# A change to a kernel

A Trainium2 kernel in Tile. Each change is traced through the code before it is run; then its result is given, and at the end why.

## The inputs

From the reference program:

~~~python
D_MODEL = 1024
BATCH = 1
SEQ = 512
DEPTH = 2
CHUNK = 64
N_A = max(1, DEPTH // 2)
N_B = DEPTH - N_A
GDN_HEADS = 8
GDN_HEAD_DIM = 128
GDN_WIDTH = GDN_HEADS * GDN_HEAD_DIM
CONV_WIDTH = 4
SB_HEADS = 16
SB_HEAD_DIM = 64
SB_WIDTH = SB_HEADS * SB_HEAD_DIM
Q_BLOCK = 128
EPS = 1e-6
DEPTH_2 = 1
ATT_HEADS = 16
ATT_KV_HEADS = 2
ATT_HEAD_DIM = 64
WINDOW = 128
ROPE_DIM = ATT_HEAD_DIM // 4
ROPE_THETA = 500000.0
ML_HEADS = 8
ML_QK_DIM = 64
ML_V_DIM = 128
ML_CHUNK = 64
GATE_CAP = 15.0
PEER_HEADS = 8
PEER_KEY_DIM = 128
N_KEYS = 128
N_EXPERTS = N_KEYS * N_KEYS
PEER_TOPK = 16
PEER_TOKEN_BLOCK = 128
ATT_Q_W = ATT_HEADS * ATT_HEAD_DIM
ATT_KV_W = ATT_KV_HEADS * ATT_HEAD_DIM
ML_QK_W = ML_HEADS * ML_QK_DIM
ML_V_W = ML_HEADS * ML_V_DIM
IN_SPLITS = (ATT_Q_W, ATT_KV_W, ATT_KV_W, ML_QK_W, ML_QK_W, ML_V_W, ML_HEADS, ML_HEADS, ML_V_W, D_MODEL, D_MODEL)
IN_WIDTH = ATT_Q_W + 2 * ATT_KV_W + 2 * ML_QK_W + 2 * ML_V_W + 2 * ML_HEADS + 2 * D_MODEL
def setup_inputs(seed=0):
    out = dict(first_inputs(seed))
    for name, value in second_inputs(seed + 1).items():
        if name != "x":
            out[name + "_2"] = value
    return out
def setup_inputs(seed=0):
    import zlib
    import numpy as np
    out = dict(_drawn_inputs(seed))
    spreads = {}
    factors = {'norm_g': 3.134,
     'o_gain_a': 4.105,
     'kv_norm_g': 5.047,
     'b_ada_kv': 3.674,
     'k_gain': 8.0,
     'q_gain_b': 8.0,
     'ml_i_bias_2': 64.0,
     'q_norm_gain_2': 37.782,
     'k_norm_gain_2': 33.661,
     'attn_sinks_2': 64.0,
     'ml_out_norm_gain_2': 30.4,
     'norm1_gain_2': 2.878,
     'norm2_gain_2': 8.0}
    for name, (base, spread) in spreads.items():
        noise = np.random.default_rng([zlib.crc32(name.encode()), seed]).standard_normal(out[name].shape)
        drawn = base * np.exp(spread * noise) if base else spread * noise
        out[name] = __import__('jax').numpy.asarray(drawn.astype(out[name].dtype))
    for name, factor in factors.items():
        out[name] = (out[name] * factor).astype(out[name].dtype)
    return out
~~~

## The kernel

This version passes the check below. Parts that the changes do not touch are left out, as marked.

~~~python
# ... lines 1 to 5 stand in the diff
from concourse import mybir
from concourse._compat import with_exitstack
F32 = mybir.dt.float32
F32R = mybir.dt.float32r
I32 = mybir.dt.int32
U32 = mybir.dt.uint32
BF16 = mybir.dt.bfloat16
AF = mybir.ActivationFunctionType
ALU = mybir.AluOpType
AX = mybir.AxisListType
P = 128
T = 512
D = 1024
KC = D // P
NT = T // P
# ... lines 21 to 25 left out
class Net:
    def __init__(self, ctx, tc, a, dump=None):
        self.ctx, self.tc, self.nc, self.a = ctx, tc, tc.nc, a
        self._dump = dump
        self.const = ctx.enter_context(tc.tile_pool(name="const", bufs=1))
        self.xp = ctx.enter_context(tc.tile_pool(name="xp", bufs=1))
        self.psst = ExitStack()
        self.ps = self.psst.enter_context(tc.tile_pool(name="ps", bufs=2, space=bass.MemoryType.PSUM))
        self.uid = 0
        self.rms, self.spare = None, []
        self.wstack = ExitStack()
        ctx.callback(self.wstack.close)
        self.ring(2, 3, 2)
    def dump(self, name, ap):
        if self._dump and name in self._dump:
            self.nc.sync.dma_start(self._dump[name], ap)
    def ring(self, blocks, raw, split, part=KC):
# ... lines 43 to 46 left out
        self.ws = self.wstack.enter_context(self.tc.tile_pool(name=f"ws{self.uid}", bufs=split, side="right"))
    def pj(self):
        if self.spare:
            tag = self.spare.pop(0)
            if tag != "pj":
                return self.pg(tag)
        self.uid += 1
        return self.ps.tile([P, 512], F32, tag="pj", name=f"pj{self.uid}")
    def psum(self, stack, **bufs):
        self.uid += 1
        self.pp = stack.enter_context(self.tc.tile_pool(name=f"pp{self.uid}", bufs=1, space=bass.MemoryType.PSUM))
        self.pbufs = bufs
        self.tag = next(iter(bufs))
    def pg(self, tag=None):
        self.uid += 1
        tag = tag or self.tag
        return self.pp.tile([P, 512], F32, tag=tag, name=f"{tag}{self.uid}", bufs=self.pbufs[tag])
# ... lines 64 to 75 left out
    def split(self, h, l, src, ea=None, eb=None):
        nc = self.nc
        if ea is None:
            nc.scalar.activation(h, src, AF.Copy)
        else:
            ea.tensor_copy(h, src)
        return (eb or nc.vector).tensor_tensor(l, src, h.bitcast(F32), op=ALU.subtract)
    def mm3(self, out, lh, ll, rh, rl, start, stop):
        mm = self.nc.tensor.matmul
        mm(out, lh, rh, start=start, stop=False)
        mm(out, lh, rl, start=False, stop=False)
        mm(out, ll, rh, start=False, stop=stop)
    def colsum(self, out, sq, n, first=True, last=True):
        for i in range(NT):
            self.nc.tensor.matmul(out[:, i:i + 1], sq[:, i * P:(i + 1) * P], self.ones[:, :1], start=first and i == 0,
                                  stop=last, skip_group_check=True)
    def rsqrt(self, pool, src, shape, scale, name, bufs=None):
        nc = self.nc
        n = math.prod(shape)
        v = pool.tile([P, n], F32, tag=f"rv{n}", name=f"rv_{name}", **({} if bufs is None else {"bufs": bufs}))
        nc.vector.tensor_scalar(v, src, scale, EPS, op0=ALU.mult, op1=ALU.add)
        nc.gpsimd.tensor_tensor(v, v, self.mhalf[:, :n], op=ALU.pow)
        return v
    def rows_of(self, cols, psum=None):
        p = self.pg(psum)
        for i in range(NT):
            self.nc.tensor.transpose(p[:, i * P:(i + 1) * P], cols[:, i:i + 1].to_broadcast([P, P]), self.ident)
        return p
# ... lines 104 to 109 left out
        self.ident, self.ones, sel = self.load_const(const, ("id", "one", "sel"))
# ... lines 111 to 123 left out
        t = tp.tile([P, D], F32, tag="ada", name="c_tanh")
        nc.scalar.activation(t, c, AF.Tanh, scale=0.5)
# ... lines 126 to 128 left out
    def ada(self, pool, w, j, bias, out, off=False):
        nc = self.nc
        self.uid += 1
        raw = pool.tile([P, D], F32, tag="ada", name=f"ada{self.uid}")
        nc.sync.dma_start(raw, w[j])
        if not off:
            return lambda: nc.vector.tensor_tensor_reduce(raw, raw, self.c_rep, 1.0, bias, ALU.mult, ALU.add, out)
        def two():
            nc.gpsimd.tensor_tensor(raw, raw, self.c_rep, op=ALU.mult)
            nc.scalar.activation(raw, raw, AF.Copy, accum_out=out)
            nc.vector.tensor_tensor(out, out, bias, op=ALU.add)
        return two
    def rstd(self, pool, xT, name, psum=None):
        nc = self.nc
        v, self.rms = self.rms, None
        if v is None:
            sums = [None, None]
            for k in range(KC):
                sq = pool.tile([P, T], F32, tag="sq", name=f"sq_{name}{k}", bufs=KC if name == "l0" else 3)
                sums[k % 2] = self.square(xT[:, k], sq, sums[k % 2], nc.gpsimd if k % 2 else nc.vector)
            v = self.mean(sums, name)
        return self.rows_of(v, psum)
    def square(self, x, sq, before, eng):
        self.nc.scalar.activation(sq, x, AF.Square)
        if before is not None:
            eng.tensor_tensor(sq, sq, before, op=ALU.add)
        return sq
    def mean(self, sq, name):
        p = self.pj()
        for n, s in enumerate(sq):
            self.colsum(p, s, 1, n == 0, n == len(sq) - 1)
        return self.rsqrt(self.const, p[:, :NT], [NT], 1.0 / D, name)
    def modnorm(self, pool, xT, r, scale, shift, H, L, name, tag="n", bufs=None):
        for k in range(KC):
            self.modnorm_block(pool, xT, r, scale, shift, H, L, name, k, tag, bufs)
    def modnorm_block(self, pool, xT, r, scale, shift, H, L, name, k, tag="n", bufs=None):
        nc = self.nc
        n = pool.tile([P, T], F32, tag=tag, name=f"n_{name}{k}", **({} if bufs is None else {"bufs": bufs}))
        if shift is None:
            nc.vector.scalar_tensor_tensor(n, xT[:, k], scale[:, k:k + 1], r, op0=ALU.mult, op1=ALU.mult)
        else:
# ... lines 170 to 175 stand in the diff
        raws = []
        for j in range(n):
            raw = self.wr.tile([P, KC, P], F32, tag="raw", name=f"wr{self.uid}_{j}")
            nc.sync.dma_start(raw[:, ks], w[j0 + j][:, ks])
            raws.append(raw)
        parts = {}
        def at(k):
            f = k // self.part
            if f not in parts:
                fs = slice(max(f * self.part, ks.start), min((f + 1) * self.part, ks.stop))
                wh = self.ws.tile([P, self.blocks, self.part, P], F32R, tag="wh", name=f"wh{self.uid}")
                wl = self.ws.tile([P, self.blocks, self.part, P], F32R, tag="wl", name=f"wl{self.uid}")
                o = slice(fs.start - f * self.part, fs.stop - f * self.part)
                for j, raw in enumerate(raws):
                    self.split(wh[:, j, o], wl[:, j, o], raw[:, fs], eb=nc.gpsimd if self.uid % 9 else nc.vector)
                parts[f] = wh, wl
            wh, wl = parts[f]
# ... lines 193 to 198 stand in the diff
            at = self.wtile(w, j0 + g, n, ks)
            if self.part == KC:
                for k in range(ks.start, ks.stop):
                    at(k)
            for j in range(n):
                p = self.pj()
# ... lines 205 to 211 stand in the diff
            n = min(2, nblk - g)
            at = self.wtile(w, j0 + g, n)
            for i2 in range(0, NT, 2):
                p = self.pj()[:, :2 * n * P].rearrange("p (i c) -> p i c", i=2)
                for i in range(2):
                    tt = slice((i2 + i) * P, (i2 + i + 1) * P)
                    for k in range(KC):
                        self.mm3(p[:, i].rearrange("p (j c) -> p j c", j=n), H[:, k, tt], L[:, k, tt], *at(k), k == 0, k == KC - 1)
                cb(g, n, i2, p)
    def proj_small(self, w16, act, cb):
        H, L = act
        p = self.pg()
        for i in range(NT):
            for k in range(KC):
                self.mm3(p[:, i * 16:(i + 1) * 16], H[:, k, i * P:(i + 1) * P], L[:, k, i * P:(i + 1) * P],
# ... lines 227 to 232 stand in the diff
            src = x_in(j) if first else held.pop(j)
            out = x_out[:, j] if last else src
            if gate is None:
                nc.vector.tensor_tensor(out, src, p, op=ALU.add)
            else:
                nc.vector.scalar_tensor_tensor(out, p, gate[:, j:j + 1], src, op0=ALU.mult, op1=ALU.add)
            held[j] = out
# ... lines 240 to 246 stand in the diff
def _layout_cols(widths):
    o = 0
    for name, w in widths:
        COLS[name] = (o, w)
        o += w
    return o
_layout_cols([("norm_g", 16), ("b_ada", 48), ("kv_norm_g", 8), ("b_ada_kv", 16),
              ("conv_w", 96), ("o_gain", 1), ("k_gain", 1), ("q_gain", 1),
              ("norm1", 8), ("qn", 64), ("kn", 64), ("ml_gain", 8), ("norm2", 8),
              ("alog", 1), ("dtb", 1), ("mib", 1), ("mfb", 1), ("sink", 16), ("invf", 8)])
# ... lines 257 to 267 stand in the diff
        H_, DH = 8, 128
        self.mods = self.const.tile([P, 64], F32, name="mods")
        m = lambda o, n=8: self.mods[:, o:o + n]
# ... lines 271 to 277 stand in the diff
            ac = st.enter_context(tc.tile_pool(name="g_adac", bufs=1))
            hH = hp.tile([P, KC, T], F32R, tag="hH", name="hH")
            hL = hp.tile([P, KC, T], F32R, tag="hL", name="hL")
            act = (hH, hL)
            w = a["w_in_a"]
            rts = ExitStack()
            rt = rts.enter_context(tc.tile_pool(name="g_rt", bufs=1))
            with tc.tile_pool(name="g_t", bufs=2) as tmp, tc.tile_pool(name="g_ada0", bufs=self.A0) as ap0:
                xT = self.xtile("x0")
                self.ada_setup(ac, ap)
# ... lines 288 to 297 stand in the diff
                    if k % 2 == 0:
                        for cb, (p, raw) in first.items():
                            nc.sync.dma_start(raw[:, k:k + 2], w[cb][:, k:k + 2])
                        if k == 0:
                            nc.sync.dma_start(w16[0], a["w16_a"])
                            self.split(w16[1], w16[2], w16[0])
                    for j in (8 + k, k):
                        self.ada(ap0, a["w_ada"][0], j, self.col("b_ada", j, 1), self.mod0[:, j:j + 1], j in self.OFF)()
                    nc.vector.scalar_tensor_tensor(sc[:, k:k + 1], self.mod0[:, 8 + k:9 + k], 1.0, self.col("norm_g", k, 1),
                                                   op0=ALU.add, op1=ALU.mult)
                    self.modnorm_block(tmp, xT, r, sc, self.mod0[:, :8], hH, hL, "l0", k)
                    for cb, (p, raw) in first.items():
                        if k % 2 == 0:
                            parts[cb] = [tmp.tile([P, 2, P], F32R, tag=f"w0{s}", name=f"w0{s}{cb}_{k}", bufs=self.WB) for s in "hl"]
                            self.split(*parts[cb], raw[:, k:k + 2], eb=nc.gpsimd)
                        wh, wl = parts[cb]
# ... lines 314 to 320 stand in the diff
            pb, pa = pba[0:8], pba[32:40]
            G, beta, beg, kd, t1, t2, rm = (rt.tile([8, T], F32, name=f"r_{n}") for n in ("G", "beta", "beg", "kd", "t1", "t2", "rm"))
            dtb = self.col("dtb")[:8]
            nea = rw.tile([8, 1], F32, name="nea")
            nc.scalar.activation(nea, self.col("alog")[:8], AF.Exp)
            nc.scalar.activation(t1, pa, AF.Abs, bias=dtb)
            nc.scalar.activation(t1, t1, AF.Exp, scale=-1.0)
            nc.scalar.activation(t1, t1, AF.Ln, bias=1.0)
            nc.vector.tensor_scalar(t2, pa, dtb, 0.0, op0=ALU.add, op1=ALU.max)
# ... lines 330 to 336 left out
            nc.vector.tensor_tensor(kd.rearrange("p (n c) -> p n c", c=64), Gc[:, :, 63:64].to_broadcast([8, 8, 64]), Gc,
                                    op=ALU.subtract)
            nc.scalar.activation(kd, kd, AF.Exp)
            nc.scalar.activation(beta, pb, AF.Tanh, scale=0.5)
            nc.vector.tensor_scalar(beta, beta, 0.5, 0.5, op0=ALU.mult, op1=ALU.add)
            nc.vector.tensor_tensor(beg, beta, t2, op=ALU.mult)
            pc = self.pg("n")
            for q, rr in enumerate((G, beta, beg, kd)):
                for i in range(NT):
                    nc.tensor.transpose(pc[:, (q * NT + i) * 8:(q * NT + i + 1) * 8], rr[:, i * P:(i + 1) * P], self.ident[:8, :8])
            gcol = rw.tile([P, 4, NT, 8], F32, name="gcol")
            nc.vector.tensor_copy(gcol, pc[:, :4 * NT * 8].rearrange("p (q i h) -> p q i h", q=4, i=NT))
            rr = rw.tile([P, T], F32R, name="rr")
            nc.vector.memset(rr.bitcast(F32), 0.0)
            self.split(rr[0:8], rr[32:40], G)
            self.split(rr[64:72], rr[96:104], beta)
            rts.close()
            self.hs = st.enter_context(tc.tile_pool(name="g_hs", bufs=1))
            hd = st.enter_context(tc.tile_pool(name="g_hd", bufs=1))
# ... lines 356 to 361 left out
            def conv(cb, p):
                t = hd.tile([P, T], F32, tag="y", name=f"y{cb}", bufs=self.YB)
                cw = lambda j: cwh[:, j * 24 + cb:j * 24 + cb + 1]
                nc.scalar.activation(t, p, AF.Identity, scale=cw(3))
                for s in (1, 2, 3):
                    nc.vector.scalar_tensor_tensor(t[:, s:], p[:, :T - s], cw(3 - s), t[:, s:], op0=ALU.mult, op1=ALU.add)
                th = hd.tile([P, T], F32, tag="th", name=f"th{cb}", bufs=2)
                nc.scalar.activation(th, t, AF.Tanh)
                nc.vector.scalar_tensor_tensor(t, th, 1.0, t, op0=ALU.add, op1=ALU.mult)
                y[cb] = t
            def silu_z(cb, p):
                t = hd.tile([P, T], F32, tag="z", name=f"z{cb}", bufs=4)
                nc.scalar.activation(t, p, AF.Tanh, scale=0.5)
                nc.vector.scalar_tensor_tensor(t, t, 1.0, p, op0=ALU.add, op1=ALU.mult)
                y[24 + cb] = t
            late = [(w_, j0 + j, bias[:, j:j + 1], o[:, j:j + 1]) for w_, j0, n, bias, o in (
                (a["w_ada"][0], 16, 8, self.col("b_ada", 16, 8), self.mod0[:, 16:24]),
                (a["w_ada_kv"], 0, 16, self.col("b_ada_kv"), self.modk),
                (a["w_ada"][1], 0, 24, self.col("b_ada", 24, 24), self.mod1)) for j in range(n)]
            came = [self.ada(ap, *late.pop(0)) for _ in range(2)]
            owed = [0.0]
            def aside(ins):
                owed[0] += self.RATE
                if owed[0] < 1:
                    return
                owed[0] -= 1
                if came:
                    with tc.issue_after(ins.ins):
                        came.pop(0)()
# ... lines 391 to 430 stand in the diff
    def rep(self, j, rr):
# ... lines 432 to 445 stand in the diff
        sq = new("sq", [T], 2)
        pk = self.pg()
        for i in range(NT):
            nc.tensor.transpose(pk[:, i * P:(i + 1) * P], k[:, i * P:(i + 1) * P], self.ident)
        for i in range(NT):
            tt = slice(i * P, (i + 1) * P)
            nc.scalar.activation(sq[:, tt], pk[:, tt], AF.Square, accum_out=ss[:, i:i + 1])
        nc.vector.tensor_scalar(ss, ss, EPS, None, op0=ALU.add)
# ... lines 454 to 480 stand in the diff
                tt = slice((i2 + i) * P, (i2 + i + 1) * P)
                for j, x in enumerate((kb, q)):
# ... lines 483 to 511 stand in the diff
            if lv > 1:
                pW = self.pg()
                for i in range(NT):
                    nc.tensor.transpose(pW[:, i * P:(i + 1) * P], X[:, i], self.ident)
                XT = new(f"XT{v}", [NT, P])
                nc.scalar.copy(XT, v4(pW))
            pY = self.pg()
            for i in range(NT):
# ... lines 520 to 544 stand in the diff
            pr, qr = slice(b * 64, b * 64 + 64), slice(64 - b * 64, 128 - b * 64)
            R, pS = ps[:, b * 256:b * 256 + P], ps[:, b * 256 + P:b * 256 + 256]
            if S is not None:
# ... lines 548 to 553 stand in the diff
                if S is None:
                    nc.vector.tensor_copy(S2, pS)
# ... lines 556 to 563 stand in the diff
            nc.scalar.activation(u[:, i], o[:, i], AF.Square, accum_out=ss[:, i:i + 1])
        for _ in range(2):
            nc.vector.tensor_tensor(ss, ss, rq, op=ALU.mult)
# ... lines 567 to 572 stand in the diff
DH_SCALE = float(128 ** -0.5)
class Sb(Gdn):
    def headnorm(self, pool, name, gain, out, after=None, swap=None):
        nc = self.nc
        xs = {}
        def cb(g, n, i2, p):
            w = 2 * n
            x = pool.tile([P, T], F32, tag="nsq", name=f"nsq_{name}{g}_{i2}", bufs=3)[:, :w * 128]
            x = x.rearrange("p (i a b) -> p i a b", i=2, b=64)
            pv = p.rearrange("p i (a b) -> p i a b", b=64)
            nc.scalar.activation(x, pv, AF.Square)
            ss = pool.tile([P, 2, w], F32, tag=f"nss{w}", name=f"nss_{name}{g}_{i2}")
            nc.vector.tensor_reduce(ss, x, axis=AX.X, op=ALU.add)
            r = self.rsqrt(pool, ss.rearrange("p i a -> p (i a)"), [2 * w], 1.0 / 64, f"{name}{g}_{i2}")
            r = r.rearrange("p (i a) -> p i a", i=2).unsqueeze(3).to_broadcast([P, 2, w, 64])
            nc.vector.tensor_tensor(x, pv, r, op=ALU.mult)
            if after is not None:
                after(x, i2)
            xs[i2] = x
            if i2 < NT - 2:
                return
            for j in range(n):
                for which in (0, 1)[:1 if swap is None else 2]:
                    pT = self.pg(self.TT)
                    for t2 in range(0, NT, 2):
                        src = xs[t2][:, :, 2 * j:2 * j + 2]
                        if which:
                            sw = pool.tile([P, 2, 2, 64], F32, tag="nsw", name=f"nsw_{name}{g}_{t2}")
                            for e in range(2):
                                nc.gpsimd.tensor_copy(sw[:, :, e], src[:, :, 1 - e])
                            src = sw
                        for i in range(2):
                            t0 = (t2 + i) * P
                            nc.tensor.transpose(pT[:, t0:t0 + P], src[:, i].rearrange("p a b -> p (a b)"), self.ident)
                    nc.scalar.activation(swap if which else out(g + j), pT, AF.Copy, scale=gain)
        return cb
    def sb(self, x1):
        nc, tc, a = self.nc, self.tc, self.a
        with ExitStack() as st:
            self.ring(2, self.R1, *self.S1)
            self.psum(st, l=6)
            self.TT = "l"
            hp = st.enter_context(tc.tile_pool(name="s_h", bufs=1))
            kv = st.enter_context(tc.tile_pool(name="s_kv", bufs=1))
            wk = st.enter_context(tc.tile_pool(name="s_wk", bufs=2))
            big = lambda tag, name: hp.tile([P, KC, T], F32R, tag=tag, name=name)
            kH, kL, hH, hL = big("kH", "kH"), big("kL", "kL"), big("hH1", "hH1"), big("hL1", "hL1")
# ... lines 620 to 637 left out
            oH, oL = big("kH", "oH1"), big("kL", "oL1")
            z = {}
            def silu_z(j, p):
                t = z[j] = wk.tile([P, T], F32, tag="z1", name=f"z1_{j}", bufs=3)
                nc.vector.tensor_scalar(t, p, -80.0, None, op0=ALU.max)
                nc.scalar.activation(t, t, AF.Exp, scale=-1.0)
                nc.scalar.activation(t, t, AF.Ln, bias=1.0)
                nc.scalar.activation(t, t, AF.Exp, scale=-1.0)
                nc.vector.tensor_tensor(t, t, p, op=ALU.mult)
# ... lines 647 to 661 left out
    def sb_pair(self, wk, j, kT, qT, v, idr, sbm, nui, nones):
        nc = self.nc
        mm = nc.tensor.matmul
# ... lines 665 to 677 left out
        new = lambda tag, n, dt=F32, bufs=1: wk.tile([P, bank[n].shape[1]], dt, tag=tag, name=f"{tag}_{n}_{j}", bufs=bufs)
# ... lines 679 to 705 left out
class Second(Sb):
# ... lines 707 to 734 left out
    def rope(self, pool, cos, sin, gain, w):
        nc = self.nc
        def after(x, i2):
# ... lines 738 to 742 left out
            x1, x2 = x[:, :, :, 0:8], x[:, :, :, 8:16]
# ... lines 744 to 748 left out
    def window_pair(self, wk, j, qT, kTx, v, wmask, idr, aH, aL):
        nc = self.nc
        mm = nc.tensor.matmul
# ... lines 752 to 754 left out
        for t2 in range(0, NT, 2):
# ... lines 756 to 758 left out
            for e in range(2):
                L = self.pg("l").rearrange("p (i s) -> p i s", i=2)
# ... lines 761 to 802 left out
    def gate_rows(self, rows, rw, tmp, act):
# ... lines 804 to 822 left out
        nc.scalar.activation(t, t, AF.Exp, scale=-1.0)
# ... lines 824 to 842 left out
        bc = lambda ap: ap.unsqueeze(2).to_broadcast([8, 8, 64])
        nc.vector.tensor_tensor(ch(M), ch(M), bc(mp), op=ALU.max)
        wi, ws = row("wi"), row("ws")
        nc.vector.tensor_tensor(ch(wi), bc(mp), ch(M), op=ALU.subtract)
        nc.scalar.activation(wi, wi, AF.Exp)
        nc.vector.tensor_tensor(ch(ws), ch(av), bc(ml), op=ALU.subtract)
        nc.scalar.activation(ws, ws, AF.Exp)
        nc.vector.tensor_tensor(b, b, M, op=ALU.add)
        nc.scalar.activation(b, b, AF.Exp, scale=-2.0)
# ... lines 852 to 857 left out
        gcol = rw.tile([P, 3, NT, 8], F32, name="mcol")
        nc.vector.tensor_copy(gcol, pc[:, :3 * NT * 8].rearrange("p (q i h) -> p q i h", q=3, i=NT))
        rr = rw.tile([P, T], F32R, name="mrr")
# ... lines 861 to 867 left out
    def mlstm_pair(self, wk, j, qT, kT, mv, gcol, rr, selp, dcm, mo, hH, hL):
        nc = self.nc
        mm = nc.tensor.matmul
        v4 = lambda t: t.rearrange("p (i c) -> p i c", i=NT)
        new = lambda tag, shape, bufs=2: wk.tile([P] + shape, F32, tag=tag, name=f"{tag}_{j}", bufs=bufs)
# ... lines 873 to 884 left out
        kw = new("mkw", [NT, 2, 64])
# ... lines 886 to 903 left out
        at = lambda i, e: num[(2 * i + e) // 3][:, (2 * i + e) % 3]
# ... lines 905 to 948 left out
    def second(self, x):
        nc, tc, a = self.nc, self.tc, self.a
        w = a["w_in"]
        with ExitStack() as st:
            hp = st.enter_context(tc.tile_pool(name="c_h", bufs=1))
            ct = st.enter_context(tc.tile_pool(name="c_c", bufs=1))
            big = lambda tag, name, dt=F32R: hp.tile([P, KC, T], dt, tag=tag, name=name)
            hH, hL = big("hH2", "hH2"), big("hL2", "hL2")
# ... lines 957 to 960 left out
            rw = st.enter_context(tc.tile_pool(name="m_rw", bufs=1))
# ... lines 962 to 970 left out
            with ExitStack() as s1:
                self.TT = "t"
                self.psum(s1, l=3, x=1, t=1, pt=1)
                wk = s1.enter_context(tc.tile_pool(name="c_wk", bufs=2))
                c1 = s1.enter_context(tc.tile_pool(name="c_c1", bufs=1))
# ... lines 976 to 997 left out
                def gates(c0, out, todo, n):
                    def gate(j, p):
# ... lines 1000 to 1002 left out
                    if n:
                        j0 = todo[0]
# ... lines 1005 to 1007 left out
                for j2 in range(0, 8, 2):
# ... lines 1009 to 1012 left out
                    if j2 == 2:
                        gcol, rr, selp = self.gate_rows(mix, rw, c1, act)
# ... lines 1015 to 1017 left out
            with ExitStack() as s2:
# ... lines 1019 to 1021 left out
                wk = s2.enter_context(tc.tile_pool(name="m_wk", bufs=2))
# ... lines 1023 to 1033 left out
                    g[j] = gp.tile([P, T], F32, tag="gate", name=f"gate{j}")
# ... lines 1035 to 1058 left out
class Peer(Second):
    NH, K = 8, 16
# ... lines 1061 to 1066 left out
    def peer(self, x, out, dense, sparse):
        nc, tc, a = self.nc, self.tc, self.a
        NH, K = self.NH, self.K
# ... lines 1070 to 1072 left out
        with ExitStack() as st:
# ... lines 1074 to 1078 left out
            s1 = ExitStack()
# ... lines 1080 to 1090 left out
            qT = s1.enter_context(tc.tile_pool(name="p_q", bufs=1)).tile([P, NH, T], F32, name="pqT")
            with tc.tile_pool(name="p_t", bufs=2) as tmp:
# ... lines 1093 to 1105 left out
            wk = s1.enter_context(tc.tile_pool(name="p_wk", bufs=1))
# ... lines 1107 to 1109 left out
            def fill(share):
# ... lines 1111 to 1124 left out
            gate, d1, d2 = self.peer_pick(wk, i0, qT, keys, small)
# ... lines 1126 to 1133 left out
            G = []
            for i in dense:
                gate, d1, d2 = self.peer_pick(wk, i, qT, keys, small)
# ... lines 1137 to 1144 left out
            self.combine(st, x, dense, i0, G, out, wait)
# ... lines 1146 to 1153 left out
    def peer_pick(self, wk, i, qT, keys, small):
        nc = self.nc
        NH, K = self.NH, self.K
        new = lambda tag, shape, dt=F32, bufs=1: wk.tile([P] + shape, dt, tag=tag, name=f"{tag}_{i}", bufs=bufs)
        ts, ti = new("ts", [NH, 2, K], bufs=2), new("ti", [NH, 2, K], U32)
        for h4 in range(0, NH, 4):
            for p in range(2):
                pr = slice(p * 64, p * 64 + 64)
                ps = self.pg("s")
# ... lines 1163 to 1179 left out
        gate = new("gate", [NH, K], bufs=2)
# ... lines 1181 to 1183 left out
        nc.vector.tensor_reduce(sm, gate, axis=AX.X, op=ALU.add)
        nc.vector.reciprocal(sm, sm)
        nc.vector.tensor_tensor(gate, gate, sm.unsqueeze(2).to_broadcast([P, NH, K]), op=ALU.mult)
# ... lines 1187 to 1250 left out
        for _ in range(n):
# ... lines 1252 to 1272 left out
        return h, l, self.split(h, l, raw, eb=eb)
    def activations(self, j, N, eb):
        wh, wl, ins = self.table("down", j, eb)
        pa = self.pj()[:, :N]
        for k in range(KC):
            ks = slice(k * P, (k + 1) * P)
# ... lines 1279 to 1282 left out
    def combine(self, st, x, dense, i0, G, out, wait):
        nc, tc = self.nc, self.tc
        mm = nc.tensor.matmul
        JG, TG, ND = self.JG, self.TG, len(dense)
        N = ND * P
        wk = st.enter_context(tc.tile_pool(name="p_k", bufs=2))
        more = st.enter_context(tc.tile_pool(name="p_raw2", bufs=3, reuse_waits="tile"))
        banks = lambda name, bufs: st.enter_context(
            tc.tile_pool(name=name, bufs=bufs, space=bass.MemoryType.PSUM, reuse_waits="tile"))
# ... lines 1292 to 1302 left out
        done = 0
        rest = len(self.gs)
        v = lambda t: t.rearrange("p (z g t) -> p z g t", z=ND, t=TG)
        for j in range(P):
# ... lines 1307 to 1325 left out
            done = (j + 1) * rest // P
# ... lines 1327 to 1346 left out
    B = []
# ... lines 1348 to 1379 left out
    parts = [col(i["norm_g"]), col(i["b_ada"]), col(i["kv_norm_g"]), col(i["b_ada_kv"]),
             col(i["conv_w_a"][0]), col(i["o_gain_a"]), col(two(i["k_gain"])), col(two(i["q_gain_b"])),
             col(i["norm1_gain_2"]), row(i["q_norm_gain_2"]), row(i["k_norm_gain_2"]),
             col(i["ml_out_norm_gain_2"]), col(i["norm2_gain_2"]),
             short(i["a_log_a"]), short(i["dt_bias_a"]), short(i["ml_i_bias_2"]), short(i["ml_f_bias_2"]),
             row(i["attn_sinks_2"]), row(INV_FREQ)]
    return np.ascontiguousarray(np.concatenate(parts, axis=1))
# ... lines 1387 to 1399 left out
    A = {"consts": consts(), "cols": columns(i), "xT": np.ascontiguousarray(i["x"][0].T), "c": i["c"]}
# ... lines 1401 to 1404 left out
        A[n] = blocks(i[n][0])
# ... lines 1406 to 1409 left out
        A[n] = blocks(i[n + "_2"][0])
# ... lines 1411 to 1430 left out
~~~

## The check

Each version is built for the chip and then run in the instruction-level simulator with its race detector on. The run must end, and the outputs must be finite and agree with the reference within bounds. A version can fail by a data race, a semaphore race, a deadlock, NaN or inf, wrong values, a read of memory that it has not written, or a refusal by the build. The simulator fills memory that was never written with NaN and refuses most reads of bytes that still belong to an earlier tile. Tile gives a tile its slot at its first write; tiles of one tag take their slots in the order in which the code first writes them, while other ready work may be reordered; a deadlock over slots is found when the kernel is built.

## Change 1, to the kernel above

~~~diff
--- before.py
+++ after.py
@@ -1,5 +1,5 @@
 import math
-from contextlib import ExitStack
+from contextlib import ExitStack, contextmanager
 import numpy as np
 import concourse.bass as bass
 import concourse.tile as tile
@@ -170,6 +170,18 @@
             nc.vector.tensor_tensor(n, xT[:, k], r, op=ALU.mult)
             nc.scalar.activation(n, n, AF.Identity, scale=scale[:, k:k + 1], bias=shift[:, k:k + 1])
         self.split(H[:, k], L[:, k], n, eb=nc.gpsimd if k % 2 else nc.vector)
+    @contextmanager
+    def in_order(self):
+        tc, bb = self.tc, self.nc.cur_bb.bb
+        n = len(bb.instructions)
+        yield
+        last = None
+        for i in list(bb.instructions)[n:]:
+            if i.engine == mybir.EngineType.PE:
+                if last is not None:
+                    tc.add_manual_dep(i, last.name, mybir.DependencyInfo(
+                        mybir.DependencyClass.NoSync, mybir.DependencyReason.DATA), reason="in_order")
+                last = i
     def wtile(self, w, j0, n=2, ks=slice(0, KC)):
         nc = self.nc
         self.uid += 1
@@ -193,6 +205,9 @@
             return wh[:, :n, k % self.part], wl[:, :n, k % self.part]
         return at
     def proj_T(self, w, j0, nblk, act, cb, ks=slice(0, KC)):
+        for _ in self.proj_steps(w, j0, nblk, act, cb, ks):
+            pass
+    def proj_steps(self, w, j0, nblk, act, cb, ks=slice(0, KC)):
         H, L = act
         for g in range(0, nblk, self.blocks):
             n = min(self.blocks, nblk - g)
@@ -205,7 +220,9 @@
                 for k in range(ks.start, ks.stop):
                     wh, wl = at(k)
                     self.mm3(p, wh[:, j], wl[:, j], H[:, k], L[:, k], k == ks.start, k == ks.stop - 1)
-                cb(g + j, p)
+                    if k == ks.stop - 1:
+                        cb(g + j, p)
+                    yield
     def proj_tok(self, w, j0, nblk, act, cb):
         H, L = act
         for g in range(0, nblk, 2):
@@ -227,6 +244,9 @@
                          w16[0][:, k], w16[1][:, k], k == 0, k == KC - 1)
         cb(p[:, :NT * 16].rearrange("p (i c) -> p i c", i=NT))
     def residual(self, w, act, gate, x_in, x_out, scratch=None, parts=(slice(0, KC),)):
+        for _ in self.residual_steps(w, act, gate, x_in, x_out, scratch, parts):
+            pass
+    def residual_steps(self, w, act, gate, x_in, x_out, scratch=None, parts=(slice(0, KC),)):
         nc = self.nc
         held = {}
         def cb(j, p, first, last):
@@ -240,7 +260,7 @@
             if last:
                 held["sq"] = self.square(out, src if scratch is None else scratch(j), held.get("sq"), nc.vector)
         for ks in parts:
-            self.proj_T(w, 0, KC, act, lambda j, p: cb(j, p, ks is parts[0], ks is parts[-1]), ks=ks)
+            yield from self.proj_steps(w, 0, KC, act, lambda j, p, ks=ks: cb(j, p, ks is parts[0], ks is parts[-1]), ks=ks)
         self.uid += 1
         self.rms = self.mean([held["sq"]], f"x{self.uid}")
 COLS = {}
@@ -257,11 +277,12 @@
 class Gdn(Net):
     SPARE_SB, SPARE_2, SPARE_P = "pj pj l l", "pj pj l l", "pj pj s s"
     RAW, SB_, PART = 3, 3, 2
-    FIRST, OFF, A0, WB, SPARE_0, SQ = (0, 8, 16), (), 12, 6, "v0", 8
+    FIRST, OFF, A0, WB = (0, 8, 16, 1, 9), (), 10, 10
     SP = 5
     YB = 8
-    EARLY_A, EARLY_OUT = (slice(0, 7), slice(7, 8)), (slice(0, 6), slice(6, 8))
-    RATE, LV = 1.0, 100
+    EARLY_A, EARLY_OUT = (slice(0, 6), slice(6, 8)), (slice(0, 6), slice(6, 8))
+    RATE = 1.0
+    FILL, PREP = 2.0, 1.0
     S1, S2, S3, R1 = (3, 4), (6, 2), (3, 4), 3
     def gdn(self):
         nc, tc, a = self.nc, self.tc, self.a
@@ -271,7 +292,7 @@
         self.mod0, self.mod1, self.modk = m(0, 24), m(24, 24), m(48, 16)
         with ExitStack() as st:
             self.ring(1, self.RAW, self.SB_, self.PART)
-            self.psum(st, n=2, v0=1, v1=1, s0=1, s1=1)
+            self.psum(st, n=6)
             hp = st.enter_context(tc.tile_pool(name="g_h", bufs=1))
             rw = st.enter_context(tc.tile_pool(name="g_rows", bufs=1))
             ap = st.enter_context(tc.tile_pool(name="g_ada", bufs=2))
@@ -288,10 +309,10 @@
                 for k in range(KC):
                     (nc.sync if k % 2 else nc.scalar).dma_start(xT[:, k], a["xT"][k * P:(k + 1) * P, :])
                 first = {cb: (p, tmp.tile([P, KC, P], F32, name=f"w0_{cb}", bufs=1)) for cb, p in zip(
-                    self.FIRST, (self.pj(), self.pj(), self.pg("s0"), self.pg("v0"), self.pg("v1")))}
+                    self.FIRST, (self.pj(), self.pj(), self.pg("n"), self.pg("n"), self.pg("n")))}
                 w16 = [tmp.tile([P, KC, 40], dt, name=f"w16{n}", bufs=1) for n, dt in (("", F32), ("h", F32R), ("l", F32R))]
                 r = self.rstd(tmp, xT, "l0", psum="n")
-                pba = self.pg("s1")
+                pba = self.pg("n")
                 sc = rw.tile([P, KC], F32, name="sc0")
                 parts = {}
                 for k in range(KC):
@@ -314,7 +335,6 @@
                         self.mm3(p, wh[:, k % 2], wl[:, k % 2], hH[:, k], hL[:, k], k == 0, k == KC - 1)
                     self.mm3(pba[:40], w16[1][:, k], w16[2][:, k], hH[:, k], hL[:, k], k == 0, k == KC - 1)
                 first = {cb: p for cb, (p, _) in first.items()}
-            self.spare = self.SPARE_0.split()
             dcm, strm, *lvs, lv0t = self.load_const(rw, ("dcm", "str", "lv0", "lv1", "lv2", "lv3", "lv4", "lv5", "lv0t"))
             self.masks = dcm, strm, lvs, lv0t
             oT = self.xtile("oT")
@@ -391,40 +411,101 @@
                 if late:
                     came.append(self.ada(ap, *late.pop(0), True))
             self.aside = aside
-            def project(h):
-                for cb in range(h, 32, 8):
-                    done = (lambda j, p: conv(cb, p)) if cb < 24 else lambda j, p: silu_z(h, p)
+            def project(*cbs):
+                for cb in cbs:
+                    done = (lambda j, p, cb=cb: conv(cb, p)) if cb < 24 else lambda j, p, cb=cb: silu_z(cb - 24, p)
                     if cb in first:
                         done(0, first[cb])
                     else:
-                        self.proj_T(w, cb, 1, act, done)
-            project(0)
-            for h in range(H_):
-                self.gdn_head(hd, h, y.pop(h), y.pop(8 + h), y.pop(16 + h), y.pop(24 + h), gcol, rr, oT)
-                if h + 1 < H_:
-                    project(h + 1)
-            self.dump("oT", oT)
-            while late or came:
-                if came:
-                    came.pop(0)()
-                if late:
-                    came.append(self.ada(ap, *late.pop(0), len(late) % self.LV != 0))
-            oH = hp.tile([P, KC, T], F32R, tag="hH", name="oH")
-            oL = hp.tile([P, KC, T], F32R, tag="hL", name="oL")
-            for k in range(KC):
-                self.split(oH[:, k], oL[:, k], oT[:, k])
-            x1 = {}
+                        yield from self.proj_steps(w, cb, 1, act, done)
             def x_in(j):
                 t = hd.tile([P, T], F32, tag="y", name=f"xi{j}", bufs=self.YB) if j < self.YB else \
                     hd.tile([P, T], F32, tag="z", name=f"xi{j}", bufs=4)
                 nc.scalar.dma_start(t, a["xT"][j * P:(j + 1) * P, :])
                 return t
+            x1, heads, o_ = {}, {}, {}
             class Out:
                 def __getitem__(_, at):
                     if not x1:
                         x1[0] = self.xtile("x1")
                     return x1[0][at]
-            self.residual(a["w_out_a"], (oH, oL), self.mod0[:, 16:24], x_in, Out(), parts=self.EARLY_A)
+            def prep(h):
+                t = heads[h] = {}
+                return self.gdn_prep(hd, h, t, *(y.pop(n + h) for n in (0, 8, 16)), gcol, rr)
+            def split_o(*ks):
+                if not o_:
+                    o_["H"] = hp.tile([P, KC, T], F32R, tag="hH", name="oH")
+                    o_["L"] = hp.tile([P, KC, T], F32R, tag="hL", name="oL")
+                for k in ks:
+                    self.split(o_["H"][:, k], o_["L"][:, k], oT[:, k])
+            def tail(h):
+                yield from self.gdn_tail(h, heads.pop(h), y.pop(24 + h), oT)
+                if h + 4 >= H_:
+                    split_o(h)
+            def run(gen, n=10 ** 6):
+                for _ in range(n):
+                    if next(gen, self) is self:
+                        break
+            def weave(main, fill, n, skip=0):
+                main, owed, at = list(main), 0.0, 0
+                while main:
+                    for g in list(main):
+                        if next(g, self) is self:
+                            main.remove(g)
+                            continue
+                        at += 1
+                        if at > skip:
+                            owed += n
+                            run(fill, int(owed))
+                            owed -= int(owed)
+            def both(*gens):
+                gens = list(gens)
+                while gens:
+                    for g in list(gens):
+                        if next(g, self) is self:
+                            gens.remove(g)
+                        else:
+                            yield
+            with self.in_order():
+                run(project(0, 8, 16, 1, 9))
+                f = project(17, 24)
+                weave([prep(0)], f, 2)
+                run(f)
+                f = project(25)
+                weave([prep(1)], f, 1)
+                run(f)
+                tails = []
+                for h in range(0, H_, 2):
+                    last = h + 2 == H_
+                    if last:
+                        split_o(*range(h - 2))
+                        fill = self.residual_steps(a["w_out_a"], (o_["H"], o_["L"]), self.mod0[:, 16:24],
+                                                   x_in, Out(), parts=self.EARLY_A)
+                    else:
+                        fill = project(8 + h + 2, h + 2, 16 + h + 2, 8 + h + 3, h + 3, 16 + h + 3)
+                    weave([*tails, *(self.gdn_inverse(hd, h + e, heads[h + e]) for e in range(2))],
+                          fill, *((0.8, 12) if last else (self.FILL, 0)))
+                    rec = [self.gdn_recur(h + e, heads[h + e]) for e in range(2)]
+                    tails = [tail(h + e) for e in range(2)]
+                    if last:
+                        weave(rec, fill, 0.5)
+                        while late or came:
+                            if came:
+                                came.pop(0)()
+                            if late:
+                                came.append(self.ada(ap, *late.pop(0), True))
+                        for g in tails:
+                            run(g, 1)
+                        run(fill, 12)
+                        weave(tails, fill, 0)
+                        run(fill)
+                    else:
+                        run(fill)
+                        fill = both(prep(h + 2), prep(h + 3), project(24 + h + 2, 24 + h + 3))
+                        weave(rec, fill, self.PREP)
+                        run(fill)
+                        for g in tails:
+                            run(g, 1)
             x1 = x1[0]
             self.dump("x1", x1)
         return x1
@@ -432,14 +513,15 @@
         p = self.pg()
         self.nc.tensor.matmul(p, self.selr[:, j:j + 1].to_broadcast([P, P]), rr, start=True, stop=True)
         return p
-    def gdn_head(self, hd, h, q, k, v, z, gcol, rows, oT):
+    def gdn_tiles(self, hd, h):
+        new = lambda tag, shape, bufs=1: hd.tile([P] + shape, F32, tag=tag, name=f"{tag}{h}", bufs=bufs)
+        late = lambda tag, shape, bufs=1: self.hs.tile([P] + shape, F32, tag=tag, name=f"{tag}{h}", bufs=bufs)
+        return new, late, lambda t: t.rearrange("p (i c) -> p i c", i=NT)
+    def gdn_prep(self, hd, h, t, q, k, v, gcol, rows):
         nc = self.nc
         dcm, strm, lvs, lv0t = self.masks
         mm = nc.tensor.matmul
-        self.tag = "n"
-        new = lambda tag, shape, bufs=1: hd.tile([P] + shape, F32, tag=tag, name=f"{tag}{h}", bufs=bufs)
-        late = lambda tag, shape, bufs=1: self.hs.tile([P] + shape, F32, tag=tag, name=f"{tag}{h}", bufs=bufs)
-        v4 = lambda t: t.rearrange("p (i c) -> p i c", i=NT)
+        new, late, v4 = self.gdn_tiles(hd, h)
         cols = late("cols", [4, NT], 4)
         rk, bk, kwc, rq = (cols[:, n] for n in range(4))
         ss = new("kss", [NT], 2)
@@ -454,27 +536,42 @@
         nc.vector.reciprocal(rk, ss)
         nc.vector.tensor_tensor(cols[:, 1:3], gcol[:, 1:3, :, h], rk.unsqueeze(1).to_broadcast([P, 2, NT]), op=ALU.mult)
         nc.gpsimd.tensor_tensor(rk, ss, self.mhalf[:, :NT], op=ALU.pow)
-        kw, kd, vb = new("kw", [NT, P], 2), late("kd", [NT, P], 2), new("vb", [NT, P], 2)
-        for o, c in ((kw, kwc), (kd, gcol[:, 3, :, h])):
-            for i in range(NT):
-                nc.scalar.activation(o[:, i], pk[:, i * P:(i + 1) * P], AF.Copy, scale=c[:, i:i + 1])
-        kb = new("kb", [T])
-        nc.vector.tensor_tensor(kb, k, self.rows_of(bk), op=ALU.mult)
+        kw, kd, vb = new("kw", [NT, P], 2), late("kd", [NT, P], 4), new("vb", [NT, P], 2)
+        nc.vector.tensor_tensor(kw, v4(pk), kwc.unsqueeze(2).to_broadcast([P, NT, P]), op=ALU.mult)
+        for i in range(NT):
+            nc.scalar.activation(kd[:, i], pk[:, i * P:(i + 1) * P], AF.Copy, scale=gcol[:, 3, i, h:h + 1])
         sq = new("sq", [T], 2)
         nc.scalar.activation(sq, q, AF.Square)
+        yield
         p = self.pg()
-        self.colsum(p, sq, 1)
-        r = self.rsqrt(hd, p[:, :NT], [NT], 1.0, f"q{h}", bufs=2)
-        nc.vector.tensor_scalar(rq, r, DH_SCALE, None, op0=ALU.mult)
+        for i in range(NT):
+            nc.tensor.transpose(p[:, i * P:(i + 1) * P], v[:, i * P:(i + 1) * P], self.ident)
+        nc.vector.tensor_tensor(rk, rk, gcol[:, 1, :, h], op=ALU.mult)
+        nc.vector.tensor_tensor(vb, v4(p), rk.unsqueeze(2).to_broadcast([P, NT, P]), op=ALU.mult)
+        yield
         pG = self.rep(h, rows)
-        eg = new("eg", [T])
+        eg = new("eg", [T], 2)
         nc.scalar.activation(eg, pG, AF.Exp)
-        A, B = late("A", [NT, P], 3), new("B", [NT, P], 2)
+        A, B = late("A", [NT, P], 4), new("B", [NT, P], 2)
         for i in range(NT):
             nc.vector.scalar_tensor_tensor(A[:, i], pG[:, i * P:(i + 1) * P], gcol[:, 0, i, h:h + 1], dcm,
                                            op0=ALU.subtract, op1=ALU.add)
         nc.scalar.activation(A, A, AF.Exp)
         nc.gpsimd.tensor_tensor(B, A, strm.unsqueeze(1).to_broadcast([P, NT, P]), op=ALU.mult)
+        WQ = late("WQ", [NT, 2, 2, 64], 4)
+        c4 = lambda ap: ap.rearrange("p (i b c) -> p i b c", i=NT, b=2)
+        for b in range(2):
+            nc.gpsimd.tensor_tensor(WQ[:, :, b, 1 - b], c4(q)[:, :, b], c4(eg)[:, :, b], op=ALU.mult)
+        gl = late("gl", [8], 4)
+        nc.gpsimd.tensor_copy(gl, eg.rearrange("p (n c) -> p n c", c=64)[:, :, 63])
+        yield
+        p = self.pg()
+        self.colsum(p, sq, 1)
+        r = self.rsqrt(hd, p[:, :NT], [NT], 1.0, f"q{h}", bufs=2)
+        nc.vector.tensor_scalar(rq, r, DH_SCALE, None, op0=ALU.mult)
+        kb = new("kb", [T], 2)
+        nc.vector.tensor_tensor(kb, k, self.rows_of(bk), op=ALU.mult)
+        yield
         for i2 in range(0, NT, 2):
             p = self.pg().rearrange("p (i a c) -> p i a c", i=2, a=2)
             for i in range(2):
@@ -483,29 +580,29 @@
                     mm(p[:, i, j], k[:, tt], x[:, tt], start=True, stop=True)
             for a, x in enumerate((B, A)):
                 nc.vector.tensor_tensor(x[:, i2:i2 + 2], p[:, :, a], x[:, i2:i2 + 2], op=ALU.mult)
-        WQ = late("WQ", [NT, 2, 2, 64], 2)
-        c4 = lambda ap: ap.rearrange("p (i b c) -> p i b c", i=NT, b=2)
-        for b in range(2):
-            nc.gpsimd.tensor_tensor(WQ[:, :, b, 1 - b], c4(q)[:, :, b], c4(eg)[:, :, b], op=ALU.mult)
-        gl = late("gl", [8], 2)
-        nc.gpsimd.tensor_copy(gl, eg.rearrange("p (n c) -> p n c", c=64)[:, :, 63])
-        p = self.pg()
-        for i in range(NT):
-            nc.tensor.transpose(p[:, i * P:(i + 1) * P], v[:, i * P:(i + 1) * P], self.ident)
-        nc.vector.tensor_tensor(rk, rk, gcol[:, 1, :, h], op=ALU.mult)
-        nc.vector.tensor_tensor(vb, v4(p), rk.unsqueeze(2).to_broadcast([P, NT, P]), op=ALU.mult)
+            yield
         p = self.pg()
         for i in range(NT):
             nc.tensor.transpose(p[:, i * P:(i + 1) * P], B[:, i], self.ident)
         Ls = new("Ls", [NT, P], 2)
         nc.scalar.copy(Ls, v4(p))
-        self.tag = v = f"v{h % 2}"
+        v = f"v{h % 2}"
         bc = lambda ap: ap.unsqueeze(1).to_broadcast([P, NT, P])
         X, XT = new(f"X{v}", [NT, P], 2), new(f"XT{v}", [NT, P])
         nc.gpsimd.tensor_tensor(X, B, bc(lv0t), op=ALU.mult)
         nc.gpsimd.tensor_tensor(XT, Ls, bc(lvs[0]), op=ALU.mult)
         nc.vector.tensor_tensor(X, bc(self.ident), X, op=ALU.subtract)
         nc.vector.tensor_tensor(XT, bc(self.ident), XT, op=ALU.subtract)
+        t.update(A=A, X=X, XT=XT, Ls=Ls, vb=vb, kw=kw, kd=kd, WQ=WQ, gl=gl, rq=rq, c4=c4)
+        yield
+    def gdn_inverse(self, hd, h, t):
+        nc = self.nc
+        mm = nc.tensor.matmul
+        lvs = self.masks[2]
+        new, late, v4 = self.gdn_tiles(hd, h)
+        v = f"v{h % 2}"
+        bc = lambda ap: ap.unsqueeze(1).to_broadcast([P, NT, P])
+        X, XT, Ls, WQ = t["X"], t["XT"], t["Ls"], t["WQ"]
         for lv in range(1, 6):
             Lm = new(f"Lm{v}", [NT, P])
             nc.gpsimd.tensor_tensor(Lm, Ls, bc(lvs[lv]), op=ALU.mult)
@@ -520,25 +617,33 @@
                 mm(pY[:, i * P:(i + 1) * P], Lm[:, i], X[:, i], start=True, stop=True)
             Y = new(f"Y{v}", [NT, P])
             nc.scalar.copy(Y, v4(pY))
+            yield
             pZ = self.pg()
             for i in range(NT):
                 mm(pZ[:, i * P:(i + 1) * P], XT[:, i], Y[:, i], start=True, stop=True)
             X2 = new(f"X{v}", [NT, P], 2)
             self.aside(nc.vector.tensor_tensor(X2, X, v4(pZ), op=ALU.subtract))
             X = X2
-        u = late("u", [NT, P], 2)
+            yield
         p = self.pg()
         for i in range(NT):
-            mm(p[:, i * P:(i + 1) * P], X[:, i], vb[:, i], start=True, stop=True)
-        nc.scalar.copy(u, v4(p))
+            mm(p[:, i * P:(i + 1) * P], t["kw"][:, i], X[:, i], start=True, stop=True)
+        for b in range(2):
+            nc.scalar.copy(WQ[:, :, b, b], t["c4"](p)[:, :, b])
+        u = t["u"] = late("u", [NT, P], 2)
         p = self.pg()
         for i in range(NT):
-            mm(p[:, i * P:(i + 1) * P], kw[:, i], X[:, i], start=True, stop=True)
-        for b in range(2):
-            nc.scalar.copy(WQ[:, :, b, b], c4(p)[:, :, b])
-        o = late("ot", [NT, P], 2)
+            mm(p[:, i * P:(i + 1) * P], X[:, i], t["vb"][:, i], start=True, stop=True)
+        nc.scalar.copy(u, v4(p))
+        o = t["o"] = late("ot", [NT, P], 2)
         nc.gpsimd.memset(o[:64, 0], 0.0)
-        ps = self.pg(f"s{h % 2}")
+        yield
+    def gdn_recur(self, h, t):
+        nc = self.nc
+        mm = nc.tensor.matmul
+        late = self.gdn_tiles(None, h)[1]
+        WQ, kd, gl, u, o = (t[n] for n in ("WQ", "kd", "gl", "u", "o"))
+        ps = t["ps"] = self.pg()
         S = None
         for c in range(T // 64):
             i, b = divmod(c, 2)
@@ -548,6 +653,7 @@
                 mm(R, WQ[:, i, b].rearrange("p a c -> p (a c)"), S, start=True, stop=True, skip_group_check=True)
                 nc.vector.tensor_tensor(u[pr, i], u[pr, i], R[pr], op=ALU.subtract)
                 nc.scalar.copy(o[pr, i], R[qr])
+                yield
             if c < T // 64 - 1:
                 mm(pS, kd[pr, i], u[pr, i], start=True, stop=True, skip_group_check=True)
                 S2 = late(f"S{h % 2}", [P], 2)
@@ -556,8 +662,13 @@
                 else:
                     nc.vector.scalar_tensor_tensor(S2, S, gl[:, c:c + 1], pS, op0=ALU.mult, op1=ALU.add)
                 S = S2
+                yield
+    def gdn_tail(self, h, t, z, oT):
+        nc = self.nc
+        _, late, v4 = self.gdn_tiles(None, h)
+        A, u, o, ps, rq = (t[n] for n in ("A", "u", "o", "ps", "rq"))
         for i in range(NT):
-            mm(ps[:, i * P:(i + 1) * P], A[:, i], u[:, i], start=True, stop=True, skip_group_check=True)
+            nc.tensor.matmul(ps[:, i * P:(i + 1) * P], A[:, i], u[:, i], start=True, stop=True, skip_group_check=True)
         nc.vector.tensor_tensor(o, o, v4(ps), op=ALU.add)
         ss = late("ss", [NT], 2)
         for i in range(NT):
@@ -567,6 +678,9 @@
         r = self.rsqrt(self.hs, ss, [NT], 1.0 / 128, f"o{h}", bufs=2)
         nc.vector.tensor_tensor(r, r, rq, op=ALU.mult)
         nc.gpsimd.tensor_tensor(o, o, r.unsqueeze(2).to_broadcast([P, NT, P]), op=ALU.mult)
+        yield
+        for _ in range(2):
+            yield
         for i in range(NT):
             nc.tensor.transpose(ps[:, i * P:(i + 1) * P], o[:, i], self.ident)
         self.aside(nc.vector.scalar_tensor_tensor(oT[:, h], ps, self.ogh, z, op0=ALU.mult, op1=ALU.mult))
~~~

### Trace

1. Hunks in order.
 - Import of `contextmanager`.
 - `in_order` collects the PE instructions traced in its body and chains them with NoSync edges.
 - `proj_T` and `residual` become drivers over `proj_steps` and `residual_steps`, which yield after each k. `pj` tiles now stay open across yields.
 - Constants: FIRST has five entries, A0 is 10, WB is 10, EARLY_A is (0:6),(6:8); SPARE_0, SQ and LV go.
 - PSUM: `n=6` replaces n=2 and four single tags.
 - The head loop becomes `prep`, `gdn_inverse`, `gdn_recur` and `tail`, woven in pairs.
 - Bufs: kd 4, A 4, WQ 4, gl 4, kb 2, eg 2.

2. PSUM banks. `ps` gives pj two banks and the pool gives n six, so 8 of 8. In the first phase `r`, `pba` and three entries of `first` take five n slots, and `pc` makes six. The two pj entries of `first` are created before the pj tile of `mean`, but slots come at first write. `mean` writes first, its tile is read by `rsqrt`, and the bank then returns. `self.tag` is set by `psum` to the first key, "n", so the removed `self.tag = "n"` is not missed. `self.spare` stays `[]`, so `pj()` always gives pj.

3. Does strict PE order starve n? Strict PE order can add a slot deadlock over n here through a tile whose release waits on a PE instruction placed after a blocked one. In `gdn_prep` every `pg` tile (pk, the v transpose, pG, colsum, rows_of, A/B, the B transpose) has all its readers before the next yield. `gdn_inverse` is the same for pW, pY, pZ and the last two. Only `t["ps"]` crosses yields: two tiles, from recur to the end of tail. The next pair's `ps` are first written in its recur, after the tails have finished in the inverse weave. That leaves four slots for short tiles. Each fill has one open pj accumulation out of two. No cycle.

4. Edge direction: `tc.add_manual_dep(i, last.name, ...)` makes the later instruction the dependent, the same sense as `issue_after`, whose edge goes to the earlier instruction from the traced ones. The edges are same-engine and follow trace order, which data dependencies also follow, so the graph stays acyclic. The Trainium skill (TensorE page) says MATMULs start and complete in program order; here the data edges between PE and other engines still go through semaphores.

5. y and z slots. y has 8. First writes: 0,8,16,1,9 then 17; z gets 24. `prep(0)` pops 0,8,16 and `prep(1)` is built after `run(f)`, so y[17] exists. At h=0 the fill writes 10,2,18,11,3,19. Two slots are unused, and the other four come from y values read by prep(0) and prep(1), already traced. At h=2 the same happens after prep(2) and prep(3). z has 4: 24,25 live while 26,27 are made in the recur weave. z28 comes at h=2, after tails 0 and 1 have read theirs. At h=6, `x_in` takes eight y slots, all free since prep(6) and prep(7) ran at h=4.

6. Pair lifetimes. While recur(0,1) runs, prep(2,3) write cols, kd, A, WQ and gl: four heads, four bufs. kw, vb, Ls, X and XT of heads 0,1 were last read in inverse, before prep(2,3), so two bufs (or per-parity tags) suffice. u has 2: u2 is written at the end of inverse(2), while u0 was last used in the first part of tail(0), traced by `run(g, 1)`. ot2's memset comes in the eleventh step of inverse(2); o0 is transposed in the third round. The tag sq has 2 bufs and each prep makes two tiles. prep(3)'s second may have to wait for the writes of prep(3)'s first, a tile that is never read. The wait ends.

7. Does the residual read oH before it is written? At h=6 `split_o(*range(4))` covers 0..3; part one needs 0..5. tails 4 and 5 have consumed one yield. In the weave, round 1 gives at=4 and round 2 at=8. In round 3 both tails end, running `split_o(4)` and `split_o(5)`, and the inverses bring at=10. Round 4 gives at=12. With skip=12 the fill does not start before step 13. All six blocks are written by then.

8. Part two needs 6 and 7. Part one has 8×6=48 steps. Fill before the last tails: 14 counted inverse steps ×0.8 give 11, 28 recur steps ×0.5 give 14, plus 12, so 37. That is below 48. tails 6 and 7 then end with their splits, and `run(fill)` does the rest, including `mean`. x1 is first written in part two, after the last reads of oT, so even one slot shared by oT and x1 would not cycle. oH takes the "hH" slot after every projection was traced at h=4.

9. Gate columns: mod0[:,16:24] are the first eight entries of `late`. At least thirty inverse calls and four tail calls of `aside` precede the first residual `cb`, so they are written. The flush finishes the others, and later `aside` calls find both lists empty. Late binding is handled by `cb=cb` and `ks=ks`.

10. Operands and values. kw on VectorE has one PSUM input and one SBUF broadcast. WQ, gl, A and B on GpSimd touch only SBUF. `gcol[:, 3, i, h:h + 1]` is [P,1]. rk gets its pow before the multiplication by gcol[:,1]. WQ's two halves are written in prep and inverse, both before recur. Tail adds A·u after recur has read R and pS from `ps`. The arithmetic matches the old head.

11. Space. Phase two in KiB: hd is about 76 and hs about 42.5 (kd 8, A 8, WQ 16, u 4, ot 4, S 2, small tiles). hH and hL take 32, the ring 18, ada 8, c 4, and one x tile 16. Rows, masks and constants are partly left out, roughly 11. This comes near the 208 KiB that the Trainium skill (SBUF page) calls usable. The exact total cannot be formed because `xtile`, the constants and several tiles are in left-out lines. Phase one grows by 8 for raws and 8 for WB and shrinks by 8 through A0, also landing close. Both may fit; neither is shown to overflow.

12. Weighing. No ordering, lifetime or value fault was found. The riskiest new access is the residual's read of oH[:,4:6] while tails 4 and 5 are woven; `if at > skip:` with skip 12 closes it. The remaining doubt is SBUF space, then the builder's view of the manual edges. The forecast is a pass.

Verdict before the run: it passes the check (chance of passing: 75 in 100).

### Result

The version passed the check. It also gave the right result on a Trainium2 chip.

## Why change 1 passed

A near version read memory that it had not written, or went out of bounds:

~~~text
RuntimeError: Attempt to read data for sbuf tensor oH_4025 (id: 773) accessed memory that's potentially conflicting with
  - hH_106 (line 300, id: 13)
~~~

From that version to this one:

~~~diff
--- before.py
+++ after.py
@@ -441,5 +441,5 @@
             def tail(h):
                 yield from self.gdn_tail(h, heads.pop(h), y.pop(24 + h), oT)
-                if h + 2 >= H_:
+                if h + 4 >= H_:
                     split_o(h)
             def run(gen, n=10 ** 6):
~~~

The easiest place to break is the output projection, which now begins while heads 6 and 7 are unfinished. At `h == 6`, `split_o(*range(h - 2))` writes blocks 0 to 3 of oH and oL. The first part in `EARLY_A`, `slice(0, 6)`, also reads blocks 4 and 5, and only `tail` writes those, through `if h + 4 >= H_:` followed by `split_o(h)`. With `H_ = 8` the condition holds for heads 4 to 7, so every block has a writer.

The order also holds. In the last pair's `weave`, both older tails end in round 3 and run their splits. The count is 12 after round 4, and `at > 12` lets the fill go from 13.

The near version had `h + 2 >= H_`, true only for heads 6 and 7. Blocks 4 and 5 were then written by nobody, though the projection read them. oH reuses the slot of tag "hH", so those bytes still belonged to hH, which is the pair the message names. That the refused block was 4 or 5 is likely; the message gives no index.

The deciding rule is the check's: most reads of bytes that still belong to an earlier tile are refused. The block coverage comes from the code.

The trace in hindsight. The forecast was right. Step 7 decided it: it counted blocks 0 to 3 from `split_o`, 4 and 5 from the tails in round 3, and no fill before count 13; step 8 did the same for 6 and 7 (37 steps against 48). The block writers, the rounds and the 37 steps against 48 recount correctly.

Step 11's "hd is about 76" also recounts: the printed tags of hd give 76 KiB plus small tiles.

Step 11's fit rested on left-out lines and stayed open; the build settles it. Step 4's edge direction was inferred from `issue_after`; the pass shows only that the build accepts these edges without a cycle. The slot doubts of steps 3, 5 and 6 are settled by the build, and the chip run also gave the right result.

To carry over. When a consumer is started before all of its producers have finished, list for each block it reads the one statement that writes it, and check that the conditions of the up-front and the late writers together cover every block before that block's first read in trace order.
